# A change to a kernel

A Trainium2 kernel in raw Bass. Each change is traced through the code before it is run; then its result is given, and at the end why.

## The inputs

From the reference program:

~~~python
D_MODEL = 1024
BATCH = 1
SEQ = 256
DEPTH = 2
N_HEADS_MLA = 8
MLA_QK_NOPE = 64
MLA_QK_ROPE = 32
MLA_V = 64
MLA_Q_RANK = 768
MLA_KV_RANK = 256
MLA_QK = MLA_QK_NOPE + MLA_QK_ROPE
N_HEADS_SB = 8
SB_HEAD = 64
N_HEADS_MOBA = 8
MOBA_HEAD = 64
MOBA_BLOCK = 256
MOBA_TOPK = 3
MOBA_Q_CHUNK = 32
Q_BLOCK = 128
ROPE_THETA = 500000.0
PARTIAL_ROPE_DIM = MOBA_HEAD // 4
D_FF = 4 * D_MODEL
N_BRANCH = 3
EPS = 1e-6
NEG_INF = -1e30
W_MLA = N_HEADS_MLA * MLA_V
W_SB = N_HEADS_SB * SB_HEAD
W_MOBA = N_HEADS_MOBA * MOBA_HEAD
IN_SPLITS = (MLA_Q_RANK, MLA_KV_RANK, MLA_QK_ROPE, 3 * W_SB, 3 * W_MOBA, N_BRANCH * D_MODEL)
D_IN = sum(IN_SPLITS)
SPLIT_POINTS = [int(v) for v in np.cumsum(IN_SPLITS)[:-1]]
N_A_LAYERS = DEPTH // 2
N_B_LAYERS = DEPTH - N_A_LAYERS
N_DENSE = (DEPTH + 1) // 2
N_MOE = DEPTH // 2
ROPE_THETA_2 = 10000.0
LN_EPS = 1e-5
DN_ALPHA = (2.0 * DEPTH) ** 0.25
DN_BETA = (8.0 * DEPTH) ** -0.25
RET_HEADS = 4
RET_DK = D_MODEL // RET_HEADS
NSA_HEADS = 16
def setup_inputs(seed=0):
    out = dict(first_inputs(seed))
    for name, value in second_inputs(seed + 1).items():
        if name != "x":
            out[name + "_2"] = value
    return out
def setup_inputs(seed=0):
    import zlib
    import numpy as np
    out = dict(_drawn_inputs(seed))
    spreads = {}
    factors = {'norm1_g': 3.93,
     'q_norm_g': 8.0,
     'kv_norm_g': 8.0,
     'ret_gn_g_2': 17.796,
     'cmp_k_pe_2': 8.0,
     'cmp_k_w1_2': 2.858,
     'cmp_v_pe_2': 3.748}
    for name, (base, spread) in spreads.items():
        noise = np.random.default_rng([zlib.crc32(name.encode()), seed]).standard_normal(out[name].shape)
        drawn = base * np.exp(spread * noise) if base else spread * noise
        out[name] = __import__('jax').numpy.asarray(drawn.astype(out[name].dtype))
    for name, factor in factors.items():
        out[name] = (out[name] * factor).astype(out[name].dtype)
    return out
~~~

## The kernel

This version passes the check below. Parts that the changes do not touch are left out, as marked.

~~~python
from contextlib import ExitStack
import numpy as np
import concourse.bass as bass
from concourse import mybir
F32 = mybir.dt.float32
F32R = mybir.dt.float32r
BF16 = mybir.dt.bfloat16
I32 = mybir.dt.int32
ALU = mybir.AluOpType
ACT = mybir.ActivationFunctionType
AX = mybir.AxisListType.X
P = 128
S = 256
NT = S // P
D = 1024
DEPTH = 2
RING = 4
LEAD = 3
EXPERT_RING = 12
UROWS = 2
UCOLS = 512
USIZE = UROWS * UCOLS
KB = D // P
HD = 64
NH = 8
# ... lines 26 to 34 left out
RET_H, RET_DK, RET_DV = 4, 256, 512
NSA_H, NSA_G = 16, 4
CMP_LEN, CMP_STRIDE, N_CMP, CMP_HID = 32, 16, 15, 256
D_FF2, N_EXP, D_FFE = 2816, 8, 3584
RELU2, SWIGLU, EXPERT = (512, 4, 1, 2), (256, 4, 2, 2), (512, 8, 1, 1)
# ... lines 40 to 47 stand in the diff
        chunks += [(l, "a", i * 512, 3 * D + i * 512) for i in range(4)]
        after += [base + 4 + 3 * i for i in range(24)]
        own += [True] * 24
        rest = [(l, "b", 2 * D + i * 512, 5 * D + i * 512) for i in range(2)]
        if l + 1 < DEPTH:
            rest += [(l + 1, "b", i * 512, i * 512) for i in range(4)]
        chunks += rest
        after += [base + ATT_UNITS + 8 * n + 6 + 2 * i for n in range(len(rest)) for i in range(4)]
        own += [False] * (4 * len(rest))
# ... lines 57 to 63 stand in the diff
FIRST_EXPERT_RAW = FIRST_EXPERT_UNIT + len(RAW_MODS)
def mods_through(unit):
    return sum(MOD_AFTER[m] <= unit for m in RAW_MODS)
def mods_after(unit):
# ... lines 68 to 81 stand in the diff
    tok = np.arange(S, dtype=f)
    def table(freqs, fn):
        ang = tok[:, None] * freqs[None, :]
        return fn(ang).astype(f).reshape(NT, P, -1).transpose(1, 0, 2).reshape(P, -1)
# ... lines 86 to 90 left out
    parts = {
        "ident": p == q, "minus_from": np.where(p >= q, -1.0, 0.0), "minus": -np.ones((P, P)), "ones": np.ones((P, P)), "earlier": p < q,
        "causal": np.concatenate([np.zeros((P, P)), np.where(q <= p, 0.0, NEG)], 1),
        "iota": np.broadcast_to(q, (P, P)),
# ... lines 95 to 104 left out
    const = np.concatenate([np.asarray(parts[n], f) for n, _ in CONST_WIDTHS], axis=1)
# ... lines 106 to 113 left out
    def at(self, name, more=0):
        v = self.n.get(name, 0) + more
        for reg, stride in self.loops:
            if stride.get(name):
                v = reg * stride[name] + v
        return v
    def add(self, name, k=1):
        self.n[name] = self.n.get(name, 0) + k
# ... lines 122 to 151 left out
class Silent:
    def _nothing(self, *a, **k):
        return self
    wait_ge = sem_inc = then_inc = drain = matmul = transpose = activation = dma_start = _nothing
# ... lines 156 to 159 left out
    before, loops = dict(c.n), c.loops
# ... lines 161 to 173 left out
def program(nc, a, consts, decays, out):
    ctx = ExitStack()
    with ctx:
        def sb(name, shape, dt=F32):
            return ctx.enter_context(nc.sbuf_tensor(name, shape, dt))
        def sem(name):
            return ctx.enter_context(nc.semaphore(name))
        raw = sb("raw", [P, RING, USIZE])
        whi = sb("whi", [P, RING, USIZE], F32R)
        wlo = sb("wlo", [P, RING, USIZE], F32R)
        const = sb("const", [P, NCONST])
        x = sb("x", [P, NT, D])
        work = sb("work", [P, NT, D])
# ... lines 187 to 190 left out
        c_col = sb("c_col", [P, KB])
        mod_a = sb("mod_a", [P, 3 * D])
        mod_b = sb("mod_b", [P, 3 * D])
        gain_a = sb("gain_a", [P, D])
        gain_b = sb("gain_b", [P, D])
        att = sb("att", [P, 6144])
        rope_tab = sb("rope_tab", [P, NT, 2 * (16 + 8)])
        st = sb("st", [P, 160])
        nmax = sb("nmax", [P, 32])
        rsum = sb("rsum", [P, 32])
        ident16 = sb("ident16", [P, P], BF16)
        masks16 = sb("masks16", [P, 3 * P], BF16)
        causal16, strict16 = masks16[:, P:3 * P], masks16[:, 0:2 * P]
# ... lines 204 to 206 left out
        ps = ctx.enter_context(nc.psum_tensor("ps", [P, 8, 512], F32))
        with ExitStack() as attentions:
            proj = attentions.enter_context(nc.sbuf_tensor("proj", [P, NT, 2560], F32))
            qT = attentions.enter_context(nc.sbuf_tensor("qT", [P, NH, S], F32))
            kT = attentions.enter_context(nc.sbuf_tensor("kT", [P, NH, S], F32))
            mod_sum = attentions.enter_context(nc.sbuf_tensor("mod_sum", [P, 2, 512], F32))
# ... lines 213 to 220 left out
        def k_(name):
            return const[:, CONST_AT[name][0]:CONST_AT[name][1]]
        ident = k_("ident")
# ... lines 224 to 236 left out
        job_dve = sem("job_dve")
        src_ready = sem("src_ready")
        vec_ready = sem("vec_ready")
        act_ready = sem("act_ready")
# ... lines 241 to 246 left out
        comb_free = sem("comb_free")
        gain_a_ready, gain_b_ready = sem("gain_a_ready"), sem("gain_b_ready")
        gain_a_used, gain_b_used = sem("gain_a_used"), sem("gain_b_used")
        bias_ready = [sem(f"bias_ready{i}") for i in range(4)]
        bias_used = [sem(f"bias_used{i}") for i in range(4)]
        mod_used, mod_summed = sem("mod_used"), sem("mod_summed")
        ada_ready = sem("ada_ready")
        key_ready = sem("key_ready")
# ... lines 255 to 266 stand in the diff
        side_p = [att[:, i * 1024:(i + 1) * 1024] for i in range(2)]
        side_pT = [att[:, 3072 + g * 1024:4096 + g * 1024] for g in range(3)]
        side_out = att[:, 0:1024].rearrange("p (t n) -> p t n", t=NT)
        stick_p = [att[:, g * 1024:(g + 1) * 1024] for g in range(3)]
        stick_lb = att[:, 3072:4096]
        stick_keep = [att[:, 4096:5120], att[:, 5120:6144], att[:, 5120:6144]]
        stick_out = att[:, 3072:4096].rearrange("p (t n) -> p t n", t=NT)
        scores_at = ps[:, 4:6, :].rearrange("p b n -> p (b n)")
        q_up = mod_a[:, 0:1536].rearrange("p (t n) -> p t n", t=NT)
        k_cat = work[:, :, 0:768]
        act_tmp = att[:, 0:1024].rearrange("p (t n) -> p t n", t=NT)
        hidden = att[:, 1024:2048].rearrange("p (t n) -> p t n", t=NT)
# ... lines 279 to 288 left out
        CW = NSA_G * N_CMP
# ... lines 290 to 305 left out
        CH = NH * N_CMP
# ... lines 307 to 310 left out
        NSA_GROUPS = [(s, kind, t, h0, n) for s in range(2) for kind in range(2) for t, h0, n in HEAD_GROUPS]
# ... lines 312 to 326 left out
        def pe_program(pe, c):
            def clear(e):
                e.wait_ge(t_lo, c.at("t", 2))
                e.wait_ge(job_act, c.at("job_a", 1))
                e.wait_ge(job_dve, c.at("job_d", 1))
# ... lines 332 to 337 left out
            def unit(e, lhs, tiles, k0, banks, width, first, last, blocks=UROWS, at=0):
                slot, _ = c.slot()
# ... lines 340 to 347 left out
                for t in range(tiles):
                    for j in range(blocks):
                        w = slice(j * USIZE // blocks, j * USIZE // blocks + width)
                        mm = e.matmul(ps[0:lhs[2], banks[t], at:at + width], lhs[0][:, k0 + j, t * P:t * P + lhs[2]],
                                      wlo[:, slot, w], start=False, stop=last and j == blocks - 1)
                mm.then_inc(unit_used, 1)
# ... lines 354 to 356 left out
            def half_unit(e, lhs, t, ahead, k0, bank, width, first, last, blocks=UROWS, at=0):
                slot, _ = c.slot(ahead)
# ... lines 359 to 365 left out
                for j in range(blocks):
                    w = slice(j * USIZE // blocks, j * USIZE // blocks + width)
                    mm = e.matmul(ps[:, bank, at:at + width], lhs[0][:, k0 + j, t * P:(t + 1) * P], wlo[:, slot, w],
                                  start=False, stop=last and j == blocks - 1)
                return mm
            def by_tile(e, lhs, group, between={}, tell=False):
                for t in range(NT):
                    for i, (k0, banks, width, first, last, blocks, at) in enumerate(group):
                        for piece in between.get((t, i), ()):
                            piece(e)
                        mm = half_unit(e, lhs, t, i if t == 0 else 0, k0, banks[t], width, first, last, blocks, at)
                        if t == 0:
                            if last and tell:
                                mm.then_inc(tile_used, 1)
                            continue
                        mm.then_inc(unit_used, 1)
# ... lines 382 to 453 left out
            def side_turn(e, src, blocks):
                e.wait_ge(job_act, c.at("job_a", 1))
                e.wait_ge(job_dve, c.at("job_d", 1))
                turn(e, src, blocks)
            def sum_modulation(e):
                n = c.n.get("mod", 0)
                e.wait_ge(t_lo, c.at("t", 2))
                e.wait_ge(job_dve, c.at("job_d", 1))
                e.wait_ge(mod_used, 4 * n + 4)
                e.matmul(ps[:, 7, :], k_("ones"), mod_sum[:, n % 2, :], start=True, stop=True).then_inc(mod_summed, 1)
                c.add("mod")
                c.add("job_d")
# ... lines 466 to 476 left out
            def side_scores(g, paired):
                t, h0, n = HEAD_GROUPS[g]
                per, w = 512 // (P * (t + 1)), P * (t + 1)
                def piece(e):
# ... lines 481 to 495 left out
                    mm.then_inc(score_ready, 1)
# ... lines 497 to 509 left out
            def side_outputs(v, paired):
                def piece(e):
                    e.wait_ge(job_act, c.at("job_a", 1))
                    e.wait_ge(job_dve, c.at("job_d", 1))
# ... lines 514 to 520 left out
                    mm.then_inc(pv_ready, 1)
# ... lines 522 to 527 left out
            def stick_scores(g):
                def piece(e):
# ... lines 530 to 532 left out
                    else:
                        e.wait_ge(job_act, c.at("job_a", 1))
                        e.wait_ge(job_dve, c.at("job_d", 1))
# ... lines 536 to 548 left out
                    mm.then_inc(score_ready, 1)
                return piece
            def stick_sums(g):
                def piece(e):
# ... lines 553 to 561 left out
                    mm.then_inc(score_ready, 1)
# ... lines 563 to 744 left out
                def at(w, *pieces):
                    c.weave.setdefault(base + SIDE + w, []).extend(pieces)
# ... lines 747 to 837 left out
            def retention(e):
# ... lines 839 to 859 left out
                for h in range(RET_H):
                    for b in range(2):
                        mm = e.matmul(ps[:, 0, h * P:(h + 1) * P], kT[:, 2 * h + b, P:S],
                                      qT[:, 2 * h + b, P:S], start=b == 0, stop=b == 1)
                mm.then_inc(score_ready, 1)
# ... lines 865 to 893 left out
            def sparse_attention(e):
# ... lines 895 to 930 left out
                def keys(e, bank):
                    for b in range(2):
                        mm = e.matmul(ps[:, bank, 0:CW], cmp_w2_twice[:, b * P:(b + 1) * P], cmp_hidT[:, b, :],
                                      start=b == 0, stop=b == 1)
                    return mm
                def values(e, bank):
                    for s in range(2):
                        for b in range(2):
                            mm = e.matmul(ps[0:CH, bank, s * HD:(s + 1) * HD], cmp_hid_heads[:, b, s * CH:(s + 1) * CH],
# ... lines 940 to 950 left out
            def experts(e):
# ... lines 952 to 955 left out
                def fill(e, bank):
                    n = 0
                    for b in range(KB):
                        for part, r in ((xh, router_h), (xh, router_l), (xl, router_h)):
                            mm = e.matmul(ps[0:N_EXP, bank, 0:S], r[:, b, :], part[:, b, :],
# ... lines 961 to 979 left out
                def gather(b):
                    def columns(half, part):
                        def fill(e, bank):
                            for j in range(4):
                                k = half * 4 + j
                                for t in range(NT):
                                    mm = e.matmul(ps[:, bank, j * P:(j + 1) * P], part[:, t, k * P:(k + 1) * P],
# ... lines 987 to 993 left out
                def scatter(b):
                    def part(t, n):
                        def piece(e):
# ... lines 997 to 999 left out
                            e.wait_ge(comb_free, c.at("comb", 1))
# ... lines 1001 to 1007 left out
                def one_expert(e, b, last=False):
# ... lines 1009 to 1015 left out
                    else:
# ... lines 1017 to 1020 left out
                        e.sem_inc(pe_tick, 1)
# ... lines 1022 to 1028 left out
                def one_round(e, r):
# ... lines 1030 to 1043 left out
                    one_expert(e, 0)
                    one_expert(e, 1, last=True)
                    for piece in scatter(1):
                        piece(e)
                loop(e, c, n_rounds, one_round)
# ... lines 1049 to 1056 stand in the diff
            swiglu_dense(pe)
            sparse_attention(pe)
            experts(pe)
        def act_program(act, c):
            def split(e, ahead):
                slot, _ = c.slot(ahead)
                at, turn_ = c.raw_slot(ahead)
                src, ready = raw[:, at, :], raw_ready[at]
                if c.expert_slot(ahead):
                    at, turn_ = c.expert_slot(ahead)
                    src, ready = expert_raw[at], expert_ready[at]
                e.wait_ge(ready, turn_ * 16 + 16)
                e.wait_ge(unit_used, c.at("unit", ahead + 1))
                e.activation(whi[:, slot, :], src, ACT.Copy).then_inc(split_hi, 1)
            def pass_units(e, n, pieces={}, first=0):
# ... lines 1072 to 1078 left out
            def chunk(e, rows, read=None, pieces={}):
# ... lines 1080 to 1082 left out
                if read is None:
                    e.wait_ge(evac_dve, c.at("chunk", 2))
                    e.sem_inc(evac_act, 1)
# ... lines 1086 to 1134 left out
            def root(e, n):
                vec(e)
                e.activation(st[:, 8:8 + n], st[:, 0:n], ACT.Sqrt).then_inc(act_ready, 1)
            def root_of_squares(e, sources):
                for i, v in enumerate(sources):
                    if i:
                        e.drain()
                    if i == 0 or len(sources) == NT:
                        vec(e)
                    e.activation(att[:, 5120:5120 + v.shape[-1]], v, ACT.Square, accum_out=st[:, i:i + 1])
                e.drain()
                for i in range(0, len(sources), NT):
                    r = e.activation(st[:, 8 + i:8 + i + NT], st[:, i:i + NT], ACT.Sqrt, bias=k_("eps"),
                                     scale=1.0 / sources[i].shape[-1])
                r.then_inc(act_ready, 1)
            def ready_root(e):
                e.activation(st[:, 30:31], k_("eps"), ACT.Sqrt)
            def half_square(e, t, n):
                e.drain()
                e.activation(att[:, 5120:5632], x[:, t, n * 512:(n + 1) * 512], ACT.Square,
                             accum_out=st[:, 2 * n + t:2 * n + t + 1])
# ... lines 1156 to 1158 left out
            def tile_root(e, t):
# ... lines 1160 to 1162 left out
                e.activation(st[:, 8 + t:9 + t], st[:, 2 + t:3 + t], ACT.Sqrt, bias=st[:, 26 + t:27 + t],
                             scale=1.0 / D).then_inc(act_ready, 1)
            def nothing_to_read(e, chunks=1):
                c.add("chunk", chunks)
                e.drain().then_inc(evac_act, chunks)
# ... lines 1168 to 1181 left out
            def layer_norm_roots(e, units):
                pass_units(e, 1)
                ready_root(e)
                for t in range(NT):
                    vec(e)
                    e.activation(st[:, 8 + t:9 + t], st[:, t:t + 1], ACT.Sqrt).then_inc(act_ready, 1)
# ... lines 1188 to 1195 left out
            def side_exponentials(g, scale, paired):
                t, h0, n = HEAD_GROUPS[g]
                w = P * (t + 1)
                def piece(e):
                    c.add("score")
                    vec(e)
                    for place_, j in enumerate(bank_order(n) if paired else range(n)):
                        at, span = t * NH + h0, slice(place_ * w, (place_ + 1) * w)
                        ex = e.activation(side_p[g % 2][:, span], scores_at[:, span], ACT.Exp, scale=scale,
                                          bias=nmax[:, at + place_:at + place_ + 1], accum_out=rsum[:, at + j:at + j + 1])
# ... lines 1206 to 1210 left out
            def stick_soft(g):
                def piece(e):
# ... lines 1213 to 1216 left out
                    e.drain().then_inc(act_ready, 1)
                    e.activation(soft, soft, ACT.Exp, scale=-1.0)
                    e.drain()
                    e.activation(soft, soft, ACT.Ln, bias=1.0).then_inc(act_ready, 1)
# ... lines 1221 to 1232 left out
            def own_attention(e):
# ... lines 1234 to 1236 left out
                e.activation(cmp_p, cmp_p, ACT.Exp).then_inc(act_ready, 1)
                def exponentials(i):
# ... lines 1239 to 1242 left out
                    for place_, h in enumerate(bank_order(n)):
                        span = slice(place_ * w, (place_ + 1) * w)
                        ex = e.activation(own_p[i % 2][:, span], sc[:, span], ACT.Exp, scale=0.125,
                                          bias=nmax[:, at + place_:at + place_ + 1], accum_out=rsum[:, at + h:at + h + 1])
# ... lines 1247 to 1286 left out
            def layer(e, l):
                base = c.n.get("unit", 0)
                def at(w, *pieces):
                    c.weave.setdefault(base + SIDE + w, []).extend(pieces)
                def lat_squares(first, width, at_):
                    def piece(e):
                        if at_ == 0:
                            vec(e)
                        for t in range(NT):
                            e.drain()
                            e.activation(att[:, 5120:5120 + width], proj[:, t, first:first + width], ACT.Square,
                                         accum_out=st[:, at_ + t:at_ + t + 1])
                        e.drain()
                        r = e.activation(st[:, 8 + at_:10 + at_], st[:, at_:at_ + 2], ACT.Sqrt, bias=k_("eps"), scale=1.0 / width)
                        if at_:
                            r.then_inc(act_ready, 1)
# ... lines 1303 to 1388 left out
            def sparse_attention(e):
# ... lines 1390 to 1399 left out
                for w in range(2):
                    vec(e)
                    e.activation(flat_h[w], flat[w], ACT.Copy).then_inc(act_ready, 1)
# ... lines 1403 to 1420 left out
            def experts(e):
                turn_second(e)
                vec(e)
                e.activation(router_h, router, ACT.Copy).then_inc(act_ready, 1)
                vec(e)
                e.activation(xth, x[:, :, :], ACT.Copy).then_inc(act_ready, 1)
# ... lines 1427 to 1429 left out
                e.activation(rt[:, 0:16], rt[:, 0:16], ACT.Exp).then_inc(act_ready, 1)
# ... lines 1431 to 1446 left out
                def one_round(e, r):
# ... lines 1448 to 1456 left out
                    one_expert(e, 1, last=True)
                    output(e)
                loop(e, c, n_rounds, one_round)
            act.wait_ge(c_ready, 16)
# ... lines 1461 to 1470 stand in the diff
            mlp(act, yh, D_FF2, SWIGLU, lambda e: layer_norm_roots(e, 2))
            sparse_attention(act)
            experts(act)
            act.wait_ge(vec_ready_last, 1)
            act.activation(st[:, 8:10], st[:, 0:2], ACT.Sqrt).then_inc(last_root, 1)
# ... lines 1476 to 1479 left out
        def gather_jobs(plain, b):
            out_ = []
            for half in range(2):
                for part in range(2):
                    out_.append(plain(gathered[b][part][:, half * 4:half * 4 + 4, :],
# ... lines 1485 to 1498 left out
        def dve_program(dve, c):
            def split(e, ahead):
                slot, _ = c.slot(ahead)
                src = expert_raw[c.expert_slot(ahead)[0]] if c.expert_slot(ahead) else raw[:, c.raw_slot(ahead)[0], :]
                e.wait_ge(split_hi, c.at("unit", ahead + 1))
                e.tensor_tensor(wlo[:, slot, :], src, whi[:, slot, :].bitcast(F32),
                                ALU.subtract).then_inc(split_lo, 1)
                if not c.loops and e is not SILENT:
                    for m in mods_after(c.n.get("unit", 0) + ahead):
                        add_modulation(e, m)
            def add_modulation(e, m):
                n, total = m // 4, mod_sum[:, m // 4 % 2, :]
                if MOD_OWN[m]:
                    w = ada_raw[:, :].rearrange("p (j n) -> p j n", j=UROWS)
                    e.wait_ge(ada_ready, OWN_MODS.index(m) * 16 + 16)
                else:
                    r = RAW_OF_MOD[m]
                    w = raw[:, r % RING, :].rearrange("p (j n) -> p j n", j=UROWS)
                    e.wait_ge(raw_ready[r % RING], r // RING * 16 + 16)
                for j in range(UROWS):
                    k = m % 4 * UROWS + j
                    if k == 0:
                        if n > 1:
                            e.wait_ge(mod_summed, n - 1)
                        last = e.tensor_scalar(total, w[:, j, :], c_col[:, k:k + 1], None, ALU.mult)
                    else:
                        e.drain()
                        last = e.scalar_tensor_tensor(total, w[:, j, :], c_col[:, k:k + 1], total, ALU.mult, ALU.add)
                last.then_inc(mod_used, 1)
            def take_modulation(e):
                n = c.n.get("mod", 0)
                l, name, to, _ = MOD_CHUNKS[n]
                buf = {"a": mod_a, "b": mod_b}[name]
                e.wait_ge(bias_ready[2 * (name == "b") + (to >= 2 * D)], 16 * (l + 1))
                e.wait_ge(mod_summed, n + 1)
                e.tensor_tensor(buf[:, to:to + 512], ps[:, 7, :], buf[:, to:to + 512], ALU.add).then_inc(job_dve, 1)
                c.add("mod")
# ... lines 1536 to 1543 left out
            def chunk(e, rows, read=None, pieces=()):
# ... lines 1545 to 1547 left out
                if read is None:
                    e.wait_ge(evac_act, c.at("chunk", 2))
                    e.sem_inc(evac_dve, 1)
# ... lines 1551 to 1584 left out
            def jobs(e, copies):
                for copy in copies:
# ... lines 1587 to 1590 left out
                    if side == 1:
                        e.wait_ge(job_ready, c.at("job"))
                        copy(e, 7).then_inc(job_dve, 1)
            def plain(dst, src):
                return lambda e, bank: e.tensor_copy(dst, src(bank))
            def to_act(e):
                e.drain().then_inc(vec_ready, 1)
            def from_act(e):
                c.add("act")
                e.wait_ge(act_ready, c.at("act"))
            def to_pe(e):
                e.drain().then_inc(src_ready, 1)
# ... lines 1603 to 1605 left out
            def inverse_root(e, n):
                from_act(e)
                e.reciprocal(st[:, 16:16 + n], st[:, 8:8 + n])
                e.drain()
            def take_gain(e, which, loads=1):
                name, ready = (("ga", gain_a_ready), ("gb", gain_b_ready))[which]
                c.add(name, loads)
                e.wait_ge(ready, c.at(name) * 16)
            def scale_gain(e, mod):
                take_gain(e, 0)
                e.drain()
                e.scalar_tensor_tensor(mod[:, D:2 * D], mod[:, D:2 * D], 1.0, gain_a[:, :], ALU.add, ALU.mult)
                e.drain().then_inc(gain_a_used, 1)
            def scaled_half(e, mod, t, n):
                w = slice(n * 512, (n + 1) * 512)
                e.tensor_tensor(work[:, t, w], x[:, t, w], mod[:, D + n * 512:D + (n + 1) * 512], ALU.mult)
# ... lines 1622 to 1625 left out
            def shifted_tile(e, mod, t):
                e.scalar_tensor_tensor(work[:, t, :], work[:, t, :], st[:, 16 + t:17 + t], mod[:, 0:D], ALU.mult, ALU.add)
                to_pe(e)
# ... lines 1629 to 1746 left out
            def layer(e, l):
                base = c.n.get("unit", 0)
                def at(w, *pieces):
                    c.weave.setdefault(base + SIDE + w, []).extend(pieces)
                def lat_written(e):
                    chunks_read_by_act(e)
                    e.sem_inc(vec_ready, 1)
                def lat_norm(e):
# ... lines 1755 to 1761 left out
                    e.drain().then_inc(gain_b_used, 1)
# ... lines 1763 to 1770 left out
                def rope_tiles(src, heads, half, cos, sin):
# ... lines 1772 to 1775 left out
                    rope(e, src[:, :, :, 0:half], src[:, :, :, half:2 * half],
                         cos.rearrange("p t (o d) -> p t o d", o=1).broadcast_to(shape),
                         sin.rearrange("p t (o d) -> p t o d", o=1).broadcast_to(shape), t1, t2)
                def query_rope(e):
                    rope_tiles(q_up.rearrange("p t (h d) -> p t h d", h=NH)[:, :, :, HD:MLA_QK], NH, 16, cos_mla, sin_mla)
                    to_pe(e)
                def key_rope(e):
                    rope_tiles(mb_qkv[:, :, 0:1024].rearrange("p t (h d) -> p t h d", h=2 * NH), 2 * NH, 8, cos_mb, sin_mb)
                    e.sem_inc(bias_used[0], 1)
                    to_pe(e)
                def merged(e):
                    to_pe(e)
                def gates_used(e):
                    to_pe(e)
                    e.sem_inc(bias_used[2], 1)
                def values_used(e):
                    e.sem_inc(bias_used[3], 1)
# ... lines 1793 to 1798 stand in the diff
                at(-5, shared_key(0))
                at(-4, turned(0))
                at(-3, turned(4))
                at(-1, wide_copies(kT, P, 0))
                at(0, shared_key(1))
                at(1, stick_copy(0))
                at(2, stick_logs(0), take_modulation)
# ... lines 1806 to 1811 left out
                at(12, stick_logs(2), wide_copies(kT, MLA_QK, 0))
# ... lines 1813 to 1892 left out
                def projected(t, n):
# ... lines 1894 to 1898 left out
                    if t:
                        e.sem_inc(evac_dve, 1)
                    if t and n:
                        e.sem_inc(bias_used[1], 1)
# ... lines 1903 to 1909 left out
                def from_mlp(e):
                    def columns(t, n):
# ... lines 1912 to 1915 left out
                        if t and n:
                            e.sem_inc(evac_dve, 1)
# ... lines 1918 to 1930 left out
                    if l + 1 == DEPTH:
                        e.sem_inc(gain_a_used, 1)
# ... lines 1933 to 1952 left out
            def last_layer_norm(e):
# ... lines 1954 to 1966 left out
                e.sem_inc(gain_a_used, 1)
                e.sem_inc(gain_b_used, 1)
            def add_columns(e, t, n, src):
# ... lines 1970 to 1972 left out
                if t and n:
                    e.sem_inc(evac_dve, 1)
# ... lines 1975 to 1987 left out
            def layer_norm_by_tile(e, units, src, done=()):
# ... lines 1989 to 2011 left out
                e.sem_inc(gain_a_used, 1)
                e.sem_inc(gain_b_used, 1)
# ... lines 2014 to 2090 left out
            def sparse_attention(e):
# ... lines 2092 to 2138 left out
                for w in range(2):
# ... lines 2140 to 2144 left out
                    e.sem_inc(evac_dve, 1)
                def values(e, bank):
                    own = const[0:CH, CONST_AT["own_head"][0]:CONST_AT["own_head"][1]]
# ... lines 2148 to 2202 left out
            def own_attention(e):
# ... lines 2204 to 2216 left out
                def output(i):
                    s, kind, t, _, _ = NSA_GROUPS[i]
# ... lines 2219 to 2245 left out
            def experts(e):
# ... lines 2247 to 2259 left out
                for t in range(NT):
                    other = logit[:, t, :].rearrange("p (o f) -> p o f", o=1).broadcast_to([P, N_EXP, N_EXP])
                    own = logit[:, t, :].rearrange("p (e o) -> p e o", o=1).broadcast_to([P, N_EXP, N_EXP])
# ... lines 2263 to 2266 left out
                    e.tensor_tensor(cmp_b[:, t], cmp_b[:, t], k_("lower_index").rearrange("p (e f) -> p e f", e=N_EXP), ALU.mult)
# ... lines 2268 to 2301 left out
                e.sem_inc(rounds_ready, 1)
# ... lines 2303 to 2310 left out
                        e.tensor_scalar(onehot[b][:, t, :], k_("iota"), now[b][:, t:t + 1], now[b][:, 2 + t:3 + t],
                                        ALU.is_equal, ALU.mult)
# ... lines 2313 to 2318 left out
                def add_output(b):
                    def part(t, n):
                        def piece(e):
# ... lines 2322 to 2324 left out
                            e.scalar_tensor_tensor(x[:, t, w], ps[:, 4 + n, :], now[b][:, 4 + t:5 + t], x[:, t, w],
                                                   ALU.mult, ALU.add).then_inc(comb_free, 1)
# ... lines 2327 to 2342 left out
                def one_round(e, r):
# ... lines 2344 to 2355 left out
                    one_expert(e, N_EXP - 1, 1, last=True)
                    output(e)
                    for piece in add_output(1):
                        piece(e)
                    e.drain()
                    e.tensor_scalar(place[:, :, 0:N_EXP], place[:, :, 0:N_EXP], -float(CAP), None, ALU.add)
# ... lines 2362 to 2375 stand in the diff
            inv = const[:, CONST_AT["inv_mla"][0]:CONST_AT["inv_mb"][1]]
            for t in range(NT):
                dve.tensor_scalar(angle[:, 0, t, :], inv, posf[:, t:t + 1], None, ALU.mult)
            dve.drain()
# ... lines 2380 to 2383 left out
            flat_turns = [turns[:, w].rearrange("p t n -> p (t n)") for w in range(2)]
# ... lines 2385 to 2397 left out
            dve.tensor_scalar(st[:, 32:128], st[:, 32:128], float(np.float32(3.1415925)), float(np.float32(-3.1415925)),
                              ALU.min, ALU.max)
            to_act(dve)
            from_act(dve)
            for w, (a_mla, a_mb) in enumerate(((16, 40), (0, 32))):
# ... lines 2403 to 2428 stand in the diff
            mlp(dve, (yh, yl), D_FF2, SWIGLU, lambda e: layer_norm_by_tile(e, 2, mlp_sum))
            sparse_attention(dve)
            experts(dve)
            half_moments(dve, 0)
            last_layer_norm(dve)
            dve.sem_inc(x_done, 1)
        extra_used, rounds_ready = sem("extra_used"), sem("rounds_ready")
        last_gain, x_done = sem("last_gain"), sem("x_done")
        def sp_program(sp, c):
            def load(e, src):
                slot, _ = c.raw_slot()
# ... lines 2440 to 2454 left out
            def buffer_free(e, r):
                before = r - RING
                if before in MOD_OF_RAW:
                    e.wait_ge(mod_used, MOD_OF_RAW[before] + 1)
                elif before >= 0:
                    e.wait_ge(split_lo, before - sum(o < before for o in MOD_OF_RAW) + 1 + RING)
            def ada_rows(m):
                l, _, _, first = MOD_CHUNKS[m // 4]
                return rows(a["w_ada"][l], m % 4 * UROWS * P)[:, :, first:first + 512]
            def load_own_modulation(e, m):
                i = OWN_MODS.index(m)
                if i:
                    e.wait_ge(mod_used, OWN_MODS[i - 1] + 1)
                e.dma_start(ada_raw[:, :].rearrange("p (j n) -> p j n", j=UROWS), ada_rows(m)).then_inc(ada_ready, 16)
            def load_modulation(e, m):
                r = RAW_OF_MOD[m]
                buffer_free(e, r)
                e.dma_start(raw[:, r % RING, :].rearrange("p (j n) -> p j n", j=UROWS),
                            ada_rows(m)).then_inc(raw_ready[r % RING], 16)
            def load_expert(e, src, first=False):
                at, _ = c.expert_slot()
                e.wait_ge(split_lo, c.at("unit", 1 if first else 1 + RING - EXPERT_RING))
# ... lines 2477 to 2537 left out
            def experts(e):
# ... lines 2539 to 2550 left out
                def one_round(e, r):
                    mlp_in(e, w_in[0], D_FFE, EXPERT, 0, range(LEAD, 8))
                    loop(e, c, N_EXP - 1, one_expert)
                    def body(e, s):
                        mlp_in(e, w_in[N_EXP - 1], D_FFE, EXPERT, s + 1)
                        mlp_out(e, w_out[N_EXP - 1], EXPERT, s)
                    loop(e, c, D_FFE // 512 - 1, body)
# ... lines 2558 to 2571 stand in the diff
                loop(sp, c, 2, lambda e, i: [columns(e, a["ret_w_in_2"][0], D, i * D + (part * 2048 + side * 512))
                                             for side in range(2)])
            for kg, n in [(kg, n) for kg in range(6) for n in range(2)] + [(kg, n) for n in range(2) for kg in (6, 7)]:
                load(sp, rows(a["ret_w_out_2"][0], kg * 256)[:, :, n * 512:(n + 1) * 512])
            mlp(sp, a["ffn_w_in_2"][0], a["ffn_w_out_2"][0], D_FF2, SWIGLU)
            for i in range(2):
                columns(sp, a["nsa_w_q_2"][0], D, i * 512)
            columns(sp, a["nsa_w_q_2"][0], D, 1024, 48)
            for i in range(3):
                columns(sp, a["nsa_w_kv_2"], D, i * 512)
            columns(sp, a["cmp_k_w1_2"], 2048, 0, CMP_HID)
            columns(sp, a["cmp_v_w1_2"], 2048, 0, CMP_HID)
            for n in range(2):
                columns(sp, a["nsa_w_out_2"][0], D, n * 512)
            experts(sp)
            sp.wait_ge(x_done, 1)
            sp.dma_start(out.rearrange("o (t p) n -> p (o t) n", p=P), x[:, :, :]).then_inc(stored, 16)
            sp.wait_ge(stored, 16)
        def pool_program(pool, c):
            def broadcast(v, n):
                return v.rearrange("(o n) -> o n", o=1).broadcast_to([P, n])
            def after(e, used, name):
                c.add(name)
                e.wait_ge(used, c.at(name))
                e.sem_inc(pool_tick, 1)
            pool.memset(zero[:, :], 0.0).then_inc(zero_ready, 1)
            for s, n in ((split_lo, RING), (unit_used, RING), (evac_act, 2), (evac_dve, 2), (t_lo, 2), (job_act, 1),
                         (job_dve, 1), (comb_free, 2), (gain_a_used, 1), (gain_b_used, 1), (bias_used[1], 1), (bias_used[2], 1)):
                pool.sem_inc(s, n)
            def load_bias(e, l, region):
                buf, at, to = ((mod_a[:, 0:2 * D], 3 * D, 5 * D), (mod_a[:, 2 * D:3 * D], 2 * D, 3 * D),
                               (mod_b[:, 0:2 * D], 0, 2 * D), (mod_b[:, 2 * D:3 * D], 5 * D, 6 * D))[region]
                after(e, bias_used[region], f"bias{region}")
                e.dma_start(buf, broadcast(a["b_ada"][l][at:to], to - at)).then_inc(bias_ready[region], 16)
            def layer(e, l):
                load_bias(e, l, 1)
                after(e, gain_b_used, "gb")
                e.dma_start(gain_b[:, 0:768], broadcast(a["q_norm_g"][l], 768)).then_inc(gain_b_ready, 16)
                e.dma_start(gain_b[:, 768:1024], broadcast(a["kv_norm_g"][l], 256)).then_inc(gain_b_ready, 16)
                after(e, gain_a_used, "ga")
                e.dma_start(gain_a[:, :], broadcast(a["norm2_g"][l], D)).then_inc(gain_a_ready, 16)
                load_bias(e, l, 3)
                load_bias(e, l, 0)
                if l + 1 < DEPTH:
# ... lines 2616 to 2624 stand in the diff
            pool.dma_start(gain_a[:, :], broadcast(a["final_norm_g"], D)).then_inc(gain_a_ready, 16)
            for i in range(4):
                after(pool, gain_a_used, "ga")
                if i == 0:
                    pool.dma_start(mod_a[:, 0:1024], decays).then_inc(extra_ready, 16)
                    pool.dma_start(mod_a[:, 1024:3072], broadcast(a["ret_gn_g_2"][0], 2048)).then_inc(extra_ready, 16)
                ready = gain_a_ready if i < 3 else last_gain
                pool.dma_start(gain_a[:, :], broadcast(a["ln_g_2"][i // 2][i % 2], D)).then_inc(ready, 16)
                after(pool, gain_b_used, "gb")
# ... lines 2634 to 2646 left out
        def _(pool):
            pool_program(pool, Counts())
        @block.sync
        def _(sp):
            sp_program(sp, Counts())
        @block.tensor
        def _(pe):
            pe_program(pe, Counts())
        @block.scalar
        def _(act):
            act_program(act, Counts())
        @block.vector
        def _(dve):
# ... lines 2660 to 2665 left out
def kernel(**inputs):
# ... lines 2667 to 2669 left out
    const, decay = shape_constants()
# ... lines 2671 to 2678 left out
~~~

## The check

Each version is built for the chip and then run in the instruction-level simulator with its race detector on. The run must end, and the outputs must be finite and agree with the reference within bounds. A version can fail by a data race, a semaphore race, a deadlock, NaN or inf, wrong values, a read of memory that it has not written, or a refusal by the build. The simulator fills memory that was never written with NaN and refuses most reads of bytes that still belong to an earlier tile. The race detector takes semaphore waits and drains, with what follows from them, as order. Queue order serves between TensorE's matmuls and transposes, except in the row-tile case below; on another engine it does not order a compute instruction's write after an earlier compute instruction's read, whatever the distance. It also counts as data races, when nothing orders them, two engines on one PSUM bank and 32-partition quadrant, reads included; two matmuls from different row tiles of one tiling mode into one bank and quadrant; and two Pool instructions in which different Q7 cores both read or both write the same 16 partitions, the cores being counted from each operand's start partition. A wait on an engine's compute instruction covers its earlier compute instructions. Most reads of SBUF or PSUM bytes last written under another tensor's name are refused, padding included.

## Change 1, to the kernel above

~~~diff
--- before.py
+++ after.py
@@ -40,8 +40,10 @@
 CAP = 128
 ATT_UNITS, FF_UNITS = 88, 64
 SIDE = 24
+FIRST_MODS = 16
+FIRST_LOADS = [m for n in (2, 0) for u in range(4) for m in (4 * n + u, 4 * n + 4 + u)]
 def modulation_schedule():
-    chunks, after, own = [(0, "b", i * 512, i * 512) for i in range(4)], [-1] * 16, [False] * 16
+    chunks, after, own = [(0, "b", i * 512, i * 512) for i in range(4)], [-2] * FIRST_MODS, [True] * FIRST_MODS
     for l in range(DEPTH):
         base = l * (ATT_UNITS + FF_UNITS)
         chunks += [(l, "a", 2 * D + i * 512, 2 * D + i * 512) for i in range(2)]
@@ -57,7 +59,7 @@
     return chunks, after, own
 MOD_CHUNKS, MOD_AFTER, MOD_OWN = modulation_schedule()
 RAW_MODS = [m for m, own in enumerate(MOD_OWN) if not own]
-OWN_MODS = [m for m, own in enumerate(MOD_OWN) if own]
+OWN_MODS = [m for m, own in enumerate(MOD_OWN) if own and m >= FIRST_MODS]
 RAW_OF_MOD = {m: MOD_AFTER[m] + 1 + i for i, m in enumerate(RAW_MODS)}
 MOD_OF_RAW = {r: m for m, r in RAW_OF_MOD.items()}
 FIRST_EXPERT_UNIT = 482
@@ -68,14 +70,16 @@
     return [m for m, after in enumerate(MOD_AFTER) if after == unit]
 HEAD_GROUPS = [(0, 0, NH), (1, 0, NH // 2), (1, NH // 2, NH // 2)]
 TWO_PI = 2.0 * np.pi
-CONST_WIDTHS = [("ident", P), ("minus_from", P), ("minus", P), ("ones", P), ("earlier", P), ("causal", 2 * P), ("iota", P),
+CONST_WIDTHS = [("ident", P), ("ones", P), ("inv_mla", 16), ("inv_mb", 8), ("eps", 1),
+                ("minus_from", P), ("minus", P), ("earlier", P), ("causal", 2 * P), ("iota", P),
                 ("cmp_mask", 2 * N_CMP), ("cmp_valid", 2 * N_CMP), ("ret_cos", 2 * P), ("ret_sin", 2 * P),
-                ("nsa_cos", 64), ("nsa_sin", 64), ("inv_mla", 16), ("inv_mb", 8), ("lower_index", 64), ("eps", 1), ("not_earlier", P), ("own_head", NH)]
+                ("nsa_cos", 64), ("nsa_sin", 64), ("lower_index", 64), ("not_earlier", P), ("own_head", NH)]
 CONST_AT, _n = {}, 0
 for _name, _w in CONST_WIDTHS:
     CONST_AT[_name] = (_n, _n + _w)
     _n += _w
 NCONST = _n
+NFIRST = CONST_AT["minus_from"][0]
 def shape_constants():
     f = np.float32
     p, q = np.arange(P)[:, None], np.arange(P)[None, :]
@@ -255,12 +259,19 @@
         out_hi, out_lo = sem("out_hi"), sem("out_lo")
         pool_tick, pe_tick, dve_tick = sem("pool_tick"), sem("pe_tick"), sem("dve_tick")
         const_ready, x_ready, c_ready = sem("const_ready"), sem("x_ready"), sem("c_ready")
+        tables_ready = sem("tables_ready")
+        raw_cleared = sem("raw_cleared")
+        first_ready = [sem(f"first_ready{m}") for m in range(FIRST_MODS)]
         positions_ready = sem("positions_ready")
         zero_ready = sem("zero_ready")
         extra_ready = sem("extra_ready")
         stored = sem("stored")
         expert_raw = ([raw[:, (FIRST_EXPERT_RAW + i) % RING, :] for i in range(RING)] + [mod_b[:, i * USIZE:(i + 1) * USIZE] for i in range(3)]
                       + [work[:, i, :] for i in range(NT)] + [spare[:, i, :] for i in range(3)])
+        first_raw = [b.rearrange("p j n -> p (j n)")[:, i * USIZE:(i + 1) * USIZE] for b, n in ((proj[:, :, :], 5), (qT[:, :, :], 2), (kT[:, :, :], 2))
+                     for i in range(n)]
+        first_raw += [b[:, i * USIZE:(i + 1) * USIZE] for b, first, n in ((att, 1, 5), (mod_a, 0, 2)) for i in range(first, first + n)]
+        c_rows = att[:, 0:1024].rearrange("p (k s) -> p k s", k=KB)
         sb_qkv = mod_b[:, :].rearrange("p (t n) -> p t n", t=NT)
         mb_qkv = proj[:, :, 1024:2560]
         gates = mod_b[:, 0:2 * D].rearrange("p (t n) -> p t n", t=NT)
@@ -1049,8 +1060,26 @@
             pe.wait_ge(const_ready, 16)
             pe.wait_ge(zero_ready, 1)
             pe.wait_ge(c_ready, 17)
-            for _ in range(4):
-                sum_modulation(pe)
+            def first_product(e, m, bank):
+                e.wait_ge(first_ready[m], 16)
+                for j in range(UROWS):
+                    k = m % 4 * UROWS + j
+                    mm = e.matmul(ps[:, bank, :], c_rows[:, k, :], first_raw[m][:, j * 512:(j + 1) * 512], start=k == 0, stop=k == KB - 1)
+                return mm
+            def first_sum(e, half):
+                e.wait_ge(mod_used, 4 * half + 4)
+                e.matmul(ps[:, 2 * half + 1, :], k_("ones"), mod_sum[:, half, :], start=True, stop=True).then_inc(mod_summed, 1)
+            for u in range(4):
+                mm = first_product(pe, 8 + u, 0)
+            mm.then_inc(mod_summed, 1)
+            for u in range(4):
+                mm = first_product(pe, u, 2)
+                if u == 0:
+                    first_sum(pe, 0)
+            mm.then_inc(mod_summed, 1)
+            first_sum(pe, 1)
+            pe.sem_inc(pe_tick, 1)
+            c.add("mod", 4)
             for l in range(DEPTH):
                 layer(pe, l)
             retention(pe)
@@ -1461,10 +1490,15 @@
             act.activation(c_col[:, :], st[:, 16:24], ACT.Silu).then_inc(act_ready, 1)
             vec(act)
             act.activation(st[:, 32:128], st[:, 32:128], ACT.Sin).then_inc(act_ready, 1)
-            for u in range(LEAD):
+            act.wait_ge(x_ready, 16)
+            for t in range(NT):
+                act.activation(work[:, t, :], x[:, t, :], ACT.Square, accum_out=st[:, t:t + 1])
+            act.drain()
+            act.activation(st[:, 8:10], st[:, 0:2], ACT.Sqrt, bias=k_("eps"), scale=1.0 / D).then_inc(act_ready, 1)
+            for u in range(LEAD - 1):
                 split(act, u)
-            root_of_squares(act, [x[:, t, :] for t in range(NT)])
             turn(act, xh, KB, by_tile=(0,))
+            split(act, LEAD - 1)
             for l in range(DEPTH):
                 layer(act, l)
             retention(act)
@@ -1793,6 +1827,13 @@
                 def turned(first, blocks=4):
                     return lambda e: turn(e, yh[:, first:first + blocks, :], yl[:, first:first + blocks, :], blocks)
                 mla = float(1.0 / np.sqrt(MLA_QK))
+                def bf16_tables(e):
+                    e.wait_ge(tables_ready, 16)
+                    e.tensor_copy(ident16[:, :], ident)
+                    e.tensor_copy(causal16, k_("causal"))
+                    e.tensor_copy(masks16[:, 0:P], k_("not_earlier"))
+                if l == 0:
+                    at(-16, bf16_tables)
                 at(-11, lat_written, take_modulation)
                 at(-9, lat_norm)
                 at(-6, scaled_copies(qT, 0.125))
@@ -2362,14 +2403,12 @@
                     e.drain()
                 loop(e, c, n_rounds, one_round)
             dve.wait_ge(const_ready, 16)
-            dve.tensor_copy(ident16[:, :], ident)
-            dve.tensor_copy(causal16, k_("causal"))
-            dve.tensor_copy(masks16[:, 0:P], k_("not_earlier"))
             from_act(dve)
+            dve.tensor_copy(c_rows, c_col[:, :].rearrange("p (k o) -> p k o", o=1).broadcast_to([P, KB, P]))
             dve.drain().then_inc(c_ready, 1)
             dve.wait_ge(positions_ready, 16)
             angle = st[:, 32:128].rearrange("p (w t n) -> p w t n", w=2, t=NT)
-            turns = att[:, 0:96].rearrange("p (w t n) -> p w t n", w=2, t=NT)
+            turns = work[:, 0, 0:96].rearrange("p (w t n) -> p w t n", w=2, t=NT)
             posf = st[:, 24:26]
             dve.tensor_copy(posf, posi[:, :])
             dve.drain()
@@ -2403,26 +2442,58 @@
                 dve.tensor_copy(rope_tab[:, :, a_mla:a_mla + 16], angle[:, w, :, 0:16])
                 dve.tensor_copy(rope_tab[:, :, a_mb:a_mb + 8], angle[:, w, :, 16:24])
             dve.drain()
-            for m in range(16):
-                add_modulation(dve, m)
-                if m % 4 == 3 and m > 4:
-                    take_modulation(dve)
-            take_modulation(dve)
-            for u in range(LEAD):
-                split(dve, u)
-            dve.drain()
-            scale_gain(dve, mod_b)
-            dve.wait_ge(x_ready, 16)
-            dve.sem_inc(dve_tick, 1)
-            for _ in range(NT):
-                to_act(dve)
+            def first_sums(e, m, half):
+                total = mod_sum[:, half, :]
+                e.wait_ge(first_ready[m], 16)
+                for j in range(UROWS):
+                    k, w = m % 4 * UROWS + j, first_raw[m][:, j * 512:(j + 1) * 512]
+                    if k == 0:
+                        last = e.tensor_scalar(total, w, c_col[:, k:k + 1], None, ALU.mult)
+                    else:
+                        e.drain()
+                        last = e.scalar_tensor_tensor(total, w, c_col[:, k:k + 1], total, ALU.mult, ALU.add)
+                last.then_inc(mod_used, 1)
+            def first_scale(e, n):
+                w = slice(D + n * 512, D + (n + 1) * 512)
+                e.wait_ge(mod_summed, n + 1)
+                e.tensor_tensor(mod_b[:, w], ps[:, n, :], mod_b[:, w], ALU.add)
+                e.drain()
+                e.scalar_tensor_tensor(mod_b[:, w], mod_b[:, w], 1.0, gain_a[:, n * 512:(n + 1) * 512], ALU.add, ALU.mult)
+                e.drain()
+                for t in range(NT):
+                    v = work[:, t, n * 512:(n + 1) * 512]
+                    e.scalar_tensor_tensor(v, x[:, t, n * 512:(n + 1) * 512], st[:, 16 + t:17 + t], mod_b[:, w], ALU.mult, ALU.mult)
+                e.drain()
+                for t in range(NT):
+                    v = work[:, t, n * 512:(n + 1) * 512]
+                    e.tensor_tensor(v, v, mod_b[:, n * 512:(n + 1) * 512], ALU.add)
+            def first_shift(e, t, n):
+                v = work[:, t, n * 512:(n + 1) * 512]
+                if t == 0:
+                    e.wait_ge(mod_summed, 3 + n)
+                e.tensor_tensor(v, v, ps[:, 2 + n, :], ALU.add)
+            for u in range(4):
+                first_sums(dve, 12 + u, 0)
+            first_sums(dve, 4, 1)
+            inverse_root(dve, NT)
+            take_gain(dve, 0)
+            dve.wait_ge(bias_ready[2], 16)
+            first_scale(dve, 0)
+            first_sums(dve, 5, 1)
+            first_scale(dve, 1)
+            dve.drain().then_inc(gain_a_used, 1)
+            first_sums(dve, 6, 1)
+            first_sums(dve, 7, 1)
+            dve.sem_inc(mod_used, 8)
             for t in range(NT):
                 for n in range(2):
-                    scaled_half(dve, mod_b, t, n)
-            inverse_root(dve, NT)
-            for t in range(NT):
-                shifted_tile(dve, mod_b, t)
+                    first_shift(dve, t, n)
+                to_pe(dve)
+            c.add("mod", 4)
+            split(dve, 0)
             turn_first(dve)
+            for u in range(1, LEAD):
+                split(dve, u)
             for l in range(DEPTH):
                 layer(dve, l)
             retention(dve)
@@ -2558,14 +2629,16 @@
                     mlp_out(e, w_out[N_EXP - 1], EXPERT, D_FFE // 512 - 1)
                     mlp_in(e, w_in[0], D_FFE, EXPERT, 0, range(LEAD))
                 loop(e, c, n_rounds, one_round)
-            sp.dma_start(const[:, :], consts).then_inc(const_ready, 16)
+            sp.dma_start(const[:, 0:NFIRST], consts[:, 0:NFIRST]).then_inc(const_ready, 16)
             sp.dma_start(st[:, 16:24], a["c"].rearrange("o (k p) -> p (o k)", p=P),
                          allow_slow_non_contiguous=True).then_inc(c_ready, 16)
             sp.dma_start(posi[:, :], a["positions"].rearrange("o (t p) -> p (o t)", p=P),
                          allow_slow_non_contiguous=True).then_inc(positions_ready, 16)
-            for m in range(16):
-                load_modulation(sp, m)
-            sp.dma_start(x[:, :, :], a["x"].rearrange("o (t p) n -> p (o t) n", p=P)).then_inc(x_ready, 16)
+            for i, m in enumerate(FIRST_LOADS):
+                sp.dma_start(first_raw[m].rearrange("p (j n) -> p j n", j=UROWS), ada_rows(m)).then_inc(first_ready[m], 16)
+                if i == 7:
+                    sp.dma_start(x[:, :, :], a["x"].rearrange("o (t p) n -> p (o t) n", p=P)).then_inc(x_ready, 16)
+            sp.wait_ge(raw_cleared, 1)
             for l in range(DEPTH):
                 layer(sp, l)
             for part in range(3):
@@ -2616,9 +2689,15 @@
                     after(e, gain_a_used, "ga")
                     e.dma_start(gain_a[:, :], broadcast(a["norm1_g"][l + 1], D)).then_inc(gain_a_ready, 16)
                     load_bias(e, l + 1, 2)
+            narrow = raw[:, :, :].rearrange("p r (j n) -> p (r j) n", j=UROWS)[:, :, 352:512]
+            pool.memset(narrow, 0.0).then_inc(raw_cleared, 1)
+            pool.wait_ge(mod_used, 1)
             load_bias(pool, 0, 2)
+            pool.wait_ge(mod_used, 2)
             after(pool, gain_a_used, "ga")
             pool.dma_start(gain_a[:, :], broadcast(a["norm1_g"][0], D)).then_inc(gain_a_ready, 16)
+            pool.wait_ge(mod_used, FIRST_MODS)
+            pool.dma_start(const[:, NFIRST:], consts[:, NFIRST:]).then_inc(tables_ready, 16)
             for l in range(DEPTH):
                 layer(pool, l)
             after(pool, gain_a_used, "ga")
~~~

### Trace

1. Inventory, in diff order.
- Constants: `FIRST_MODS`, `FIRST_LOADS`; the first 16 pieces become `own` with `after` -2; `OWN_MODS` skips them.
- `CONST_WIDTHS` is reordered; `NFIRST` = 128+128+16+8+1 = 281.
- New semaphores `tables_ready`, `raw_cleared`, `first_ready[16]`; new views `first_raw` and `c_rows`.
- PE: four `sum_modulation` calls become products into banks 0 and 2, and sums into banks 1 and 3.
- ACT: squares go into `work`, two `vec` waits go, splits are reordered around `turn`.
- DVE: `bf16_tables` at weave -16; `c_rows` copy; `turns` moves to `work`; new `first_sums`, `first_scale`, `first_shift`.
- SP: short const load, 16 loads into `first_raw`, `raw_cleared` wait. Pool: `narrow` memset, three `mod_used` waits, second const load.

2. Is the raw numbering still consistent? `RAW_MODS` loses m=0..15, so units start at r=0. `RAW_OF_MOD`, `mods_through` and `FIRST_EXPERT_RAW` derive from the same list. Before, r for a later piece carried i≥16; now i starts at 0. `buffer_free` for r<4 has before<0 and needs no wait. `mods_after(unit)` with unit≥0 never meets -2. The first own piece is m=16 with `ada_ready` 16; the next waits `mod_used` 17. Consistent.

3. Do the 16 regions fit? proj holds 2*2560 = 5120, so five; qT and kT hold 2048 each, two and two; att indices 1..5 end at 6144; mod_a 0..1 ends at 2048. Sum 5+2+2+5+2 = 16. m=0..4 proj, 5..6 qT, 7..8 kT, 9..13 att, 14..15 mod_a. `c_rows` takes att 0:1024, disjoint. `load_bias` region 2 writes mod_b; region 1 writes mod_a from 2048; region 0 waits `bias_used[0]`, which has no preset and comes from `key_rope`. No overlap.

4. Do later writers overwrite these regions early? PE reads 8..11 and 0..3 itself, before layer work; DVE reads 12..15 and 4..7 before either `to_pe`. Layer evacuations need PE products that follow `src_ready`. Closed.

5. Are the numbers right? Chunk 2 (m=8..11) goes to bank 0, columns D..D+512; chunk 3 by DVE half 0 to bank 1; chunk 0 to bank 2; chunk 1 by half 1 to bank 3. k = m%4*2+j runs 0..7, start at 0 and stop at 7. `c_rows[:, k, :]` holds c in every column, so each output row is the full dot product. `first_scale` forms x * inverse root * (1+scale)*gain and then adds the bias half of mod_b; `first_shift` adds bank 2+n. The formula matches the old one.

6. `mod_summed`: product 8..11 gives 1; after the first piece of bank 2, `first_sum(0)` gives 2; bank 2 gives 3; `first_sum(1)` gives 4. DVE waits 1, 2, 3, 4 and reads banks 0, 1, 2, 3. PE writes bank 2 while DVE reads 0 and 1. The open group in bank 2 is not cleared by the bank 1 start, since the Trainium skill's PSUM page limits the clear to one bank. Later m=16 waits 3 and m=20 waits 4, after the readers of halves 0 and 1.

7. Deadlock? PE's half 0 sum needs `mod_used` 4; DVE gives it before waiting on anything from PE. At 5 DVE waits `act_ready` 3, gain and bias; Pool passes at 1 and 2. `first_scale(1)` needs sum 0. Pool's wait for 16 is met without Pool's help. `job_dve` loses four increments and PE loses four `c.add("job_d")`. No cycle.

8. `first_sums(dve, 7, 1)` raises `mod_used` from 7 to 8, and `dve.sem_inc(mod_used, 8)` follows with no drain. Could PE's wait for 8 be met by the bare increment while the last sum is in flight? The Trainium skill's PSUM page warns that a sequencer increment may fire before the engine instruction completes. By the check's terms a wait on an engine's compute instruction covers its earlier compute ones, and both increments come from one queue in order. That covers the write of half 1 if the bare increment counts as such an instruction. The passing `chunk` with `read is None` raises `evac_dve` barely too, but hidden lines decide whether it is the same case. This remains the weakest point.

9. ACT: `turns` in work is read before the drained `to_act`; ACT waits `vec`, runs Sin, waits `x_ready`, then squares over work. DVE touches work again only after `inverse_root`'s `from_act`, the third `act_ready`. DVE's read of x is ordered through the same signal. Two `vec` waits left with two `to_act`. eps is in the first 281 columns, ordered by DVE's `const_ready` and `vec`. `inverse_root` writes st 16:18, already read by Silu.

10. DVE same-engine hazards: drains stand between each update of `total`, of mod_b and of work; after `first_scale(1)` the drain precedes `first_shift`; each `to_pe` drains. `gain_a_used` gets one increment as before.

11. Split order: ACT splits 0, 1, turns, splits 2; DVE splits 0, turns, splits 1, 2. Would PE need wlo 1 before the turn ends? `by_tile=(0,)`, `turn_first` and the separate `turn_second` indicate only tile 0 is turned here, and its transposes need `src_ready` and no split. The helper bodies are left out. Tile 0 operands exist only after DVE's `turn_first`, hence after both shifts have read banks 2 and 3.

12. Unwritten raw: layer 0 begins with 1056 = 3*352 columns, and splits read the whole 1024. `narrow` clears 352:512 of all eight half rows; SP waits `raw_cleared` before its loads, and `raw_ready` carries this to ACT and DVE.

13. Late tables: columns from 281 arrive under `tables_ready`, waited at unit 8. The printed side pieces run from unit 13 on, and PE and ACT follow DVE's later drained signals. inv_mla and inv_mb stay adjacent, as the `inv` slice needs.

14. Weighing: counts, regions and values agree. The riskiest new access is PE's read of `mod_sum[:, 1, :]` after `mod_used` 8, closed by `last.then_inc(mod_used, 1)` with the following `sem_inc` in queue order; if that order is not credited, a race would come first. The forecast is a pass.

Verdict before the run: it passes the check (chance of passing: 70 in 100).

### Result

The version failed with a semaphore race.

~~~text
SemaphoreRace: PE (I-1972) waits for semaphore $150 mod_used >= 8, which can be met by DVE (I-17915) (incremented it to 5), DVE (I-17935) (incremented it to 6), DVE (I-17951) (incremented it to 7), DVE (I-17956) (incremented it to 8) and also by DVE (I-17915) (incremented it to 5), DVE (I-17935) (incremented it to 6), DVE (I-17951) (incremented it to 7), DVE (I-17957) (incremented it to 16): on hardware the wait may pass after either.
~~~

## Trying a fix

Step 8 named this. PE (I-1972) is the wait for `mod_used` 8 in `first_sum(pe, 1)`. DVE (I-17956) is `first_sums(dve, 7, 1)` and (I-17957) the bare `dve.sem_inc(mod_used, 8)`. From 7, either one passes it. The increment must follow that sum's completion, so it belongs on a drain.

~~~diff
--- before.py
+++ after.py
@@ -2485,5 +2485,5 @@
             first_sums(dve, 6, 1)
             first_sums(dve, 7, 1)
-            dve.sem_inc(mod_used, 8)
+            dve.drain().then_inc(mod_used, 8)
             for t in range(NT):
                 for n in range(2):
~~~

The drain finishes after the last sum, so its increment from 8 to 16 is ordered after all eight that PE's wait counts. The total stays 16, as Pool's wait and the later piece numbers need. The drain waits for nothing from PE, so it adds no cycle. An increment of 8 on a drain is the form `nothing_to_read` uses with `chunks`. The remaining risk is a hidden second fault, such as the banks of the left-out `turn` against `first_shift`. Chance of passing: 77 in 100.

The patched version passed the check.

The run confirms that the increment of 8 on the drain ends the race, and the forecast's risk over `turn` did not come up; nothing was run on a chip. It cures the fault, and the total of `mod_used` stays 16. The changed lines show no other bare increment of `mod_used`.

## Why change 1 failed

The Trainium skill's PSUM page decides it: a sequencer's increment waits for dispatch of earlier engine instructions, not completion. On a chip PE could therefore read `mod_sum[:, 1, :]` while its last update is in flight, so the harm is real (not run). Before the change, `add_modulation` alone raised `mod_used` in the printed lines, by `last.then_inc(mod_used, 1)`, so each count meant a completed sum.

The trace in hindsight. Step 8 is the wrong step. It quoted `dve.sem_inc(mod_used, 8)`, asked whether the bare increment could meet the wait for 8, and cited the page that says it can. It then answered with "both increments come from one queue in order" and the check's sentence that a wait on an engine's compute instruction covers earlier compute ones. It made this depend on whether that sentence reaches a semaphore operation run by the sequencer, called the point the weakest, and left it unsettled. Two things available beforehand decided it: the page's warning about a trailing nop's increment, and the arithmetic 7 + 8 = 15 ≥ 8, which the step never wrote down.

Other places in the code put the handoff on a drain, as in `e.drain().then_inc(src_ready, 1)`, and the patched version does the same. Step 8's likeness to `evac_dve` proved nothing about this pair. Step 14 then took the unsettled condition as met and called the access closed by queue order, although it ranked the right access as riskiest and noted that a race would come first if that order is not credited. The sixteen-count wait of Pool in step 7 was sound, as it needs all eight completions and the increment of 8. The step's clause that this wait is met without Pool's help is not exact: DVE reaches 16 only after the bias and gain that Pool loads. Pool issues those loads before the wait, so the conclusion of no cycle stands.

To carry over. When a change adds a bare `sem_inc` to a semaphore that engine instructions also raise on completion, add it to each count that can stand while earlier completions are still in flight, and compare with every wait. If it reaches one that the count did not already meet, while a completion that this wait counts is still in flight, order the increment after the completions that the wait counts, as on a drain, or after the wait itself; a separate semaphore also avoids the race.
